# A change to a kernel

A Trainium2 kernel in Tile. Each change is traced through the code before it is run; then its result is given, and at the end why.

## The inputs

From the reference program:

~~~python
D_MODEL = 1024
BATCH = 1
SEQ = 512
DEPTH = 2
GRID_W = 64
CTX_LEN = 256
EPS = 1e-6
N_MOD = 6
HEAD_DIM = 64
N_Q_HEADS = D_MODEL // 128
N_KV_HEADS = N_Q_HEADS // 4
Q_GROUP = N_Q_HEADS // N_KV_HEADS
Q_W = N_Q_HEADS * HEAD_DIM
KV_W = N_KV_HEADS * HEAD_DIM
Q_BLOCK = 128
ROPE_THETA = 10000.0
ROPE_AXIS_DIM = HEAD_DIM // 2
ROPE_FREQS = ROPE_AXIS_DIM // 2
GMLP_CHUNK = 128
GMLP_GROUPS = 4
GMLP_WIDTH = D_MODEL // 2
GMLP_GROUP_W = GMLP_WIDTH // GMLP_GROUPS
GLA_HEADS = 4
GLA_QK_W = D_MODEL // 4
GLA_V_W = D_MODEL // 2
GLA_DK = GLA_QK_W // GLA_HEADS
GLA_DV = GLA_V_W // GLA_HEADS
GLA_RANK = 16
GLA_TAU = 16.0
GLA_CHUNK = 64
FFN_HIDDEN = 128 * ((8 * D_MODEL // 3 + 127) // 128)
CONV_WIDTH = 3
IN_SPLITS = (GMLP_WIDTH, GMLP_WIDTH, Q_W, KV_W, KV_W, GLA_QK_W, GLA_QK_W, GLA_V_W, GLA_RANK, GLA_RANK, GLA_V_W, D_MODEL, D_MODEL, D_MODEL)
IN_WIDTH = sum(IN_SPLITS)
kernel_name = "hybrid_gated_branch_diffusion_block"
~~~

The reference program's inputs, by name, type and shape:

~~~text
x: float32 [1, 512, 1024]
c: float32 [1, 1024]
ctx: float32 [1, 256, 1024]
c_ctx: float32 [1024]
w_ada: float32 [2, 1024, 6144]
b_ada: float32 [2, 6144]
norm1_g: float32 [2, 1024]
norm2_g: float32 [2, 1024]
w_in: float32 [2, 1024, 6432]
q_norm_g: float32 [2, 64]
k_norm_g: float32 [2, 64]
gmlp_norm_g: float32 [2, 512]
w_spatial: float32 [2, 4, 128, 128]
b_spatial: float32 [2, 4, 128]
w_alpha2: float32 [2, 2, 16, 256]
b_alpha: float32 [2, 2, 256]
gla_norm_g: float32 [2, 512]
w_br_a: float32 [2, 512, 1024]
w_br_b: float32 [2, 512, 1024]
w_br_c: float32 [2, 512, 1024]
w_out: float32 [2, 1024, 1024]
w_ffn_up: float32 [2, 1024, 5632]
conv_w: float32 [2, 3, 5632]
conv_b: float32 [2, 5632]
w_ffn_down: float32 [2, 2816, 1024]
final_norm_g: float32 [1024]
~~~

## The kernel

This version passes the check below.

~~~python
import math
from contextlib import ExitStack
import numpy as np
import concourse.bass as bass
import concourse.tile as tile
from concourse import mybir
from concourse._compat import with_exitstack
F32 = mybir.dt.float32
F32R = mybir.dt.float32r
I32 = mybir.dt.int32
AF = mybir.ActivationFunctionType
ALU = mybir.AluOpType
PSUM = bass.MemoryType.PSUM
P = 128
D = 1024
KT = 8
TX = 512
TC = 256
TA = TX + TC
EPS = 1e-6
HID = 2816
NH = HID // P
GELU_C = 0.7978845608028654
GELU_A = 0.044715
RS2 = 0.7071067811865476
SWAP = [(i + 16) % 32 for i in range(32)]
C_N1, C_N2, C_BADA, C_QG, C_QGP, C_KG, C_KGP, C_GMG, C_BAL, C_GLG, C_CW, C_CB = (
    0, 8, 16, 64, 65, 66, 67, 68, 72, 76, 80, 80 + 132)
C_LAYER = 80 + 132 + 44
C_FNG = 2 * C_LAYER
C_EPS = C_FNG + 8
C_EPS4 = C_EPS + 1
NCV = C_EPS + 2
FB_W = (416, 512, 256)
@with_exitstack
def hybrid_kernel(ctx: ExitStack, tc: tile.TileContext, A: dict, out: bass.AP):
    nc = tc.nc
    V, S, G, TE = nc.vector, nc.scalar, nc.gpsimd, nc.tensor
    cnt = [0]
    ph = ["init"]
    pace = [None, None]
    def opened(name, bufs=1, **kw):
        cm = tc.tile_pool(name=name, bufs=bufs, **kw)
        return cm, cm.__enter__()
    def close(cm):
        cm.__exit__(None, None, None)
    def T(pl, shape, tag, dt=F32, bufs=None):
        cnt[0] += 1
        return pl.tile(shape, dt, tag=tag, name=f"{ph[0]}__{tag}_{cnt[0]}", **({} if bufs is None else {"bufs": bufs}))
    cp = ctx.enter_context(tc.tile_pool(name="const", bufs=1))
    wp = ctx.enter_context(tc.tile_pool(name="w", bufs=1))
    tp = ctx.enter_context(tc.tile_pool(name="tmp", bufs=1))
    hp = ctx.enter_context(tc.tile_pool(name="h", bufs=1))
    def tmp(w=TA, dt=F32):
        return T(tp, [P, w], "t", dt, bufs=4)
    def ftmp(w=TA, dt=F32):
        return T(tp, [P, w], "f", dt, bufs=2)
    ident = T(cp, [P, P], "ident")
    G.dma_start(out=ident, in_=A["ident"])
    cv = T(cp, [P, NCV], "cv")
    G.dma_start(out=cv, in_=A["cvec"])
    ones = T(cp, [P, 3, P], "ones")
    G.dma_start(out=ones, in_=A["ones"])
    mods = [T(cp, [P, 48, 2], f"mods{l}") for l in range(2)]
    amod = T(cp, [P, 8, 2], "amod")
    def wload(src, n=D):
        raw = T(wp, [P, D], "wr", bufs=4)
        nc.sync.dma_start(out=raw[:, :n], in_=src)
        return raw
    def ada_load(pl, src, nb):
        w = T(pl, [P, D], "wa", bufs=nb)
        nc.sync.dma_start(out=w, in_=src)
        return w
    def ada_tile(pl, cond, l, j, nb=2):
        w = ada_load(pl, A["w_ada"][l, j], nb)
        for i in range(2):
            junk = T(pl, [P, D], "junk", dt=mybir.dt.bfloat16, bufs=1)
            V.scalar_tensor_tensor(junk, w, 1.0, cond[:, i, :], ALU.mult, ALU.mult, accum_out=mods[l][:, j, i:i + 1])
    def ada(pl, cond, l, chunks, nb=2):
        for ch in chunks:
            for kt in range(KT):
                old, ph[0] = ph[0], f"ada{l}"
                with tc.issue_after(pace[0].ins):
                    ada_tile(pl, cond, l, ch * 8 + kt, nb)
                    if kt == KT - 1:
                        ada_bias(l, ch)
                ph[0] = old
                yield
    def first_mod(psf, k):
        raw = ada_load(condp, A["w_ada0"][k], 6)
        ps = T(psf, [P, 512], "fb")
        for q in range(KT):
            TE.matmul(out=ps[0:2, 0:P], lhsT=condT[:, 0, q, :], rhs=raw[:, q * P:(q + 1) * P],
                      start=(q == 0), stop=(q == KT - 1))
        ada_tile(condp, cond, 0, 8 + k, 6)
        b = C_BADA
        m = mods[0]
        V.tensor_tensor(out=m[:, 8 + k, :], in0=m[:, 8 + k, :], in1=cv[:, b + 8 + k:b + 9 + k].to_broadcast([P, 2]), op=ALU.add)
        V.scalar_tensor_tensor(amod[:, k, :], m[:, 8 + k, :], 1.0, cv[:, C_N1 + k:C_N1 + k + 1].to_broadcast([P, 2]),
                               ALU.add, ALU.mult)
        shr = T(xin, [2, P], "shr", bufs=2)
        S.copy(out=shr, in_=ps[0:2, 0:P])
        yield
        TE.transpose(ps[:, 256:258], shr, ident[0:2, 0:2])
        V.tensor_tensor(out=m[:, k, :], in0=ps[:, 256:258], in1=cv[:, b + k:b + k + 1].to_broadcast([P, 2]), op=ALU.add)
        yield
    def ada_bias(l, ch):
        c0 = l * C_LAYER + C_BADA + ch * 8
        m = mods[l][:, ch * 8:ch * 8 + 8, :]
        V.tensor_tensor(out=m, in0=m, in1=cv[:, c0:c0 + 8].unsqueeze(2).to_broadcast([P, 8, 2]), op=ALU.add)
    def drain(gen, n=None):
        while n is None or n > 0:
            if next(gen, "end") == "end":
                return
            if n is not None:
                n -= 1
    def ranges(W):
        return [(0, 0, TX)] if W == TX else [(0, 0, TX), (1, TX, TA)]
    def colmm(ps, lhsT, rhs, W):
        for _, a, b in ranges(W):
            TE.matmul(out=ps[:, a:b], lhsT=lhsT, rhs=rhs[:, a:b], start=True, stop=True)
    def rstd_of(ps, n):
        y0 = tmp()
        S.activation(y0[:, :n], ps, AF.Abs_reciprocal_sqrt, bias=cv[:, C_EPS:C_EPS + 1])
        y2 = tmp()
        S.activation(y2[:, :n], y0[:, :n], AF.Square, scale=RS2)
        V.scalar_tensor_tensor(y2[:, :n], ps, EPS, y2[:, :n], ALU.add, ALU.mult)
        V.scalar_tensor_tensor(y0[:, :n], y2[:, :n], 1.5, y0[:, :n], ALU.subtract, ALU.mult, reverse0=True)
        return y0
    def acc_sq(ss, first, x):
        n = x.shape[-1]
        if first:
            S.activation(ss[:, :n], x, AF.Square)
        else:
            sq = tmp()
            S.activation(sq[:, :n], x, AF.Square)
            V.tensor_tensor(out=ss[:, :n], in0=ss[:, :n], in1=sq[:, :n], op=ALU.add)
    def norm_r(ss, n, psb, tag):
        ps = T(psb, [P, 512], tag)
        TE.matmul(out=ps[:, :n], lhsT=ones[:, 0, :], rhs=ss[:, :n], start=True, stop=True)
        return rstd_of(ps[:, :n], n)
    def htiles():
        return ([T(hp, [P, TA], "hh", F32R, bufs=8) for _ in range(KT)],
                [T(hp, [P, TA], "hl", F32R, bufs=8) for _ in range(KT)])
    def set_amod(l, gcol, scale_ch):
        c = l * C_LAYER + gcol
        V.scalar_tensor_tensor(amod, mods[l][:, scale_ch * 8:scale_ch * 8 + 8, :], 1.0,
                               cv[:, c:c + 8].unsqueeze(2).to_broadcast([P, 8, 2]), ALU.add, ALU.mult)
    def h_tile(l, x, k, rg, r, shift_ch, h):
        i, a, b = rg
        n = b - a
        t = tmp()
        sh = mods[l][:, shift_ch * 8 + k, i:i + 1]
        hi, lo = h[0][k][:, a:b], h[1][k][:, a:b]
        V.scalar_tensor_tensor(t[:, :n], x[:, a:b], amod[:, k, i:i + 1], r[:, :n], ALU.mult, ALU.mult)
        S.activation(hi, t[:, :n], AF.Identity, bias=sh)
        V.scalar_tensor_tensor(lo, t[:, :n], sh, hi.bitcast(F32), ALU.add, ALU.subtract)
    def split(hi, lo, src):
        S.copy(out=hi, in_=src)
        return V.tensor_tensor(out=lo, in0=src, in1=hi.bitcast(F32), op=ALU.subtract)
    def wsplit(raw, n):
        wh = T(wp, [P, 512], "wh", F32R, bufs=4)
        wl = T(wp, [P, 512], "wl", F32R, bufs=4)
        pace[1] = split(wh[:, :n], wl[:, :n], raw)
        return wh, wl
    def wsplits(raw, K):
        return [wsplit(raw[:, k0 * P:min(k0 + 4, K) * P], min(4, K - k0) * P) for k0 in range(0, K, 4)]
    def mm3(ps, w, k, K, hi, lo, rg):
        c = (k % 4) * P
        a_h, a_l = w[k // 4][0][:, c:c + P], w[k // 4][1][:, c:c + P]
        f, e = (k == 0), (k == K - 1)
        for _, a, b in rg:
            TE.matmul(out=ps[:, a:b], lhsT=a_h, rhs=hi[k][:, a:b], start=f, stop=False)
            TE.matmul(out=ps[:, a:b], lhsT=a_h, rhs=lo[k][:, a:b], start=False, stop=False)
        for _, a, b in rg:
            TE.matmul(out=ps[:, a:b], lhsT=a_l, rhs=hi[k][:, a:b], start=False, stop=e)
    def mtile_g(psb, raw, K, hi, lo, rg):
        ps = T(psb, [P, 1024], "big")
        if isinstance(rg, int):
            rg = ranges(rg)
        w = wsplits(raw, K)
        for k in range(K):
            mm3(ps, w, k, K, hi, lo, rg)
            if k % 2 == 1 and k < K - 1:
                yield
        return ps
    def mtile(*a):
        g = mtile_g(*a)
        while True:
            try:
                next(g)
            except StopIteration as e:
                return e.value
    def gelu2(dst, ps, t):
        S.activation(t, ps, AF.Square)
        V.scalar_tensor_tensor(t, t, 1.0 / GELU_A, ps, ALU.add, ALU.mult)
        S.activation(t, t, AF.Tanh, scale=GELU_C * GELU_A)
        V.scalar_tensor_tensor(dst, t, 1.0, ps, ALU.add, ALU.mult)
    spill, xsp = A["spill"], A["xsp"]
    ph[0] = "start"
    cond_cm, condp = opened("cond0")
    x_cm, xin = opened("xin")
    condT = T(xin, [P, 2, KT, 2], "condT")
    nc.sync.dma_start(out=condT[:, 0], in_=A["condT"])
    xres = []
    for k in range(KT):
        t = T(xin, [P, TA], "xin", bufs=8)
        nc.sync.dma_start(out=t, in_=A["xc"][:, k, :])
        xres.append(t)
    S.activation(condT[:, 1], condT[:, 0], AF.Tanh, scale=0.5)
    V.scalar_tensor_tensor(condT[:, 0], condT[:, 1], 1.0, condT[:, 0], ALU.add, ALU.mult)
    V.tensor_scalar(out=condT[:, 0], in0=condT[:, 0], scalar1=0.5, scalar2=None, op0=ALU.mult)
    h = htiles()
    psf_cm, psf = opened("psf0", bufs=8, space=PSUM)
    cond = T(condp, [P, 2, D], "cond")
    onef = T(xin, [P, P], "onef")
    G.memset(onef, 1.0)
    for i in range(2):
        for q0 in (0, 4):
            pc = T(psf, [P, 512], "fb")
            for q in range(q0, q0 + 4):
                dg = T(xin, [P, P], "dg", bufs=8)
                V.tensor_scalar(out=dg, in0=ident, scalar1=condT[:, 0, q, i:i + 1], scalar2=None, op0=ALU.mult)
                TE.matmul(out=pc[:, (q - q0) * P:(q - q0 + 1) * P], lhsT=onef, rhs=dg, start=True, stop=True)
            S.copy(out=cond[:, i, q0 * P:(q0 + 4) * P], in_=pc)
    nc.sync.dma_start(out=A["csp"], in_=cond[0:1])
    sss = [T(psf, [P, 512], "fb") for _ in range(2)]
    for k in range(KT):
        sq = tmp()
        S.activation(sq, xres[k], AF.Square)
        for i, a, b in ranges(TA):
            TE.matmul(out=sss[i][:, :b - a], lhsT=ones[:, 0, :], rhs=sq[:, a:b], start=(k == 0), stop=(k == KT - 1))
    rr = []
    for l in range(2):
        W = TA if l == 0 else TX
        ntx = 6 if l == 0 else 4
        lc = l * C_LAYER
        hh, hl = h
        ph[0] = f"L{l}fb"
        def h_next(k, rg):
            h_tile(l, xres[k], k, rg, rr[rg[0]], 0, h)
        vs_cm, vsp = opened("vst%d" % l, side="right")
        vst = [T(vsp, [P, 256], "vst", F32R, bufs=6) for _ in range(6)]
        qgs = T(vsp, [P, 2], "qgs")
        V.tensor_scalar(out=qgs, in0=cv[:, lc + C_QG:lc + C_QG + 2], scalar1=0.125, scalar2=None, op0=ALU.mult)
        gv_cm, gvp = opened("gv%d" % l, side="right")
        gv = [T(gvp, [P, 512], "gv", bufs=6) for _ in range(6)]
        atok = [T(gvp, [P, 32], "atok", bufs=6) for _ in range(6)]
        al_cm, alp = opened("al%d" % l, side="right")
        wsp = T(alp, [P, 4, P], "wsp")
        G.dma_start(out=wsp, in_=A["wsp"][l])
        bsp = T(alp, [P, 4, P], "bsp")
        G.dma_start(out=bsp, in_=A["bsp"][l])
        v2 = [T(alp, [P, 512], "v2", bufs=6) for _ in range(ntx)]
        ssv = T(alp, [P, 24], "ssv")
        def v_part(ps, tok):
            t = tmp()
            gelu2(v2[tok], ps, t[:, :512])
            for g in range(4):
                j = ftmp()
                S.activation(j[:, :P], v2[tok][:, g * P:(g + 1) * P], AF.Square,
                             accum_out=ssv[:, tok * 4 + g:tok * 4 + g + 1])
        if l == 1:
            psf_cm, psf = opened("psf1", bufs=8, space=PSUM)
        order = (0, 1, 2) if l == 0 else (1, 0, 2)
        for gi in order:
            n = FB_W[gi]
            toks = range(ntx if gi == 1 else 6)
            begin = gi == order[0]
            if begin and l == 0:
                ada0 = ada(condp, cond, 0, (2,), 6)
                rr = [rstd_of(sss[i][:, :b - a], b - a) for i, a, b in ranges(TA)]
                fm = [first_mod(psf, k) for k in range(KT)]
                next(fm[0])
                next(fm[1])
                next(fm[0])
            if gi == 2:
                for tk in toks:
                    a, b = tk * P, (tk + 1) * P
                    ps = T(psf, [P, 512], "fb")[:, :n]
                    for k in range(KT):
                        wh, wl = [w_[:, (k % 2) * n:(k % 2 + 1) * n] for w_ in w[k // 2]]
                        TE.matmul(out=ps, lhsT=hh[k][:, a:b], rhs=wh, start=(k == 0), stop=False)
                        TE.matmul(out=ps, lhsT=hh[k][:, a:b], rhs=wl, start=False, stop=False)
                        TE.matmul(out=ps, lhsT=hl[k][:, a:b], rhs=wh, start=False, stop=(k == 7))
                    if tk % 2:
                        S.copy(out=gv[tk][:, 256:512], in_=ps)
                    else:
                        V.tensor_copy(out=gv[tk][:, 256:512], in_=ps)
                continue
            pss = [T(psf, [P, 512], "fb")[:, :n] for _ in toks]
            for k in range(KT):
                if k % 2 == 0:
                    raw = wload(A["w_fb%d" % gi][l, :, k * n:(k + 2) * n], 2 * n)
                if begin and l == 0:
                    if k < 6:
                        next(fm[k + 2])
                    if k < 7:
                        next(fm[k + 1])
                    for rg in ranges(W):
                        h_next(k, rg)
                elif gi == 0 and l == 1:
                    h_next(k, (1, TX, TA))
                wh, wl = wsplit(raw[:, (k % 2) * n:(k % 2 + 1) * n], n)
                if begin and l == 1 and k == 4:
                    rr.append(norm_r(sss[1], TC, psf, "fb"))
                for tk in toks:
                    a, b = tk * P, (tk + 1) * P
                    TE.matmul(out=pss[tk], lhsT=hh[k][:, a:b], rhs=wh[:, :n], start=(k == 0), stop=False)
                    TE.matmul(out=pss[tk], lhsT=hh[k][:, a:b], rhs=wl[:, :n], start=False, stop=False)
                    TE.matmul(out=pss[tk], lhsT=hl[k][:, a:b], rhs=wh[:, :n], start=False, stop=(k == 7))
                pace[0] = pace[1]
                if l == 0 and gi == 1:
                    drain(ada0, 1)
                if l == 1 and k % 2 == 0:
                    drain(ada1, 1)
            if gi == 0:
                close(x_cm)
            if order.index(gi) == 1:
                w = []
                for k in range(0, KT, 4):
                    w += wsplits(wload(A["w_fb2"][l, :, k * FB_W[2]:(k + 4) * FB_W[2]]), KT)
            for tk in toks:
                ps = pss[tk]
                if gi == 0:
                    S.copy(out=atok[tk], in_=ps[:, 128:160])
                    v4 = vst[tk].rearrange("p (a b) -> p a b", b=64)
                    src = ps[:, 0:128].rearrange("p (a b) -> p a b", b=64)
                    split(v4[:, 0:4:3, :], v4[:, 1:3, :], src)
                    V.tensor_copy(out=gv[tk][:, 0:256], in_=ps[:, 160:416])
                else:
                    v_part(ps, tk)
        close(psf_cm)
        if l == 0:
            close(cond_cm)
        psb_cm, psb = opened("psb%d" % l, bufs=3, space=PSUM)
        psm_cm, psm = opened("psm%d" % l, bufs=2, space=PSUM)
        yp_cm, yp = opened("y%d" % l)
        def ytile():
            return T(yp, [P, W], "y", F32R, bufs=12), T(yp, [P, W], "y", F32R, bufs=12)
        ph[0] = f"L{l}gla"
        yc_h, yc_l = [], []
        gla_cm, gp = opened("gla%d" % l)
        a1T = T(gp, [32, TA], "a1T")
        w2 = T(gp, [32, 4, P], "w2")
        G.dma_start(out=w2, in_=A["w2"][l])
        amask = T(gp, [P, 2, P], "amask", I32)
        G.dma_start(out=amask, in_=A["amask"])
        smask = T(gp, [P, TA], "smask", mybir.dt.bfloat16)
        G.memset(smask, 1.0)
        G.memset(smask[:, ::64], 0.0)
        at = T(psb, [P, 1024], "big")
        for tk in range(6):
            TE.transpose(at[0:32, tk * P:(tk + 1) * P], atok[tk], ident)
        S.copy(out=a1T, in_=at[0:32, :TA])
        def gla_decay(pair):
            ep, em, dcs = [], [], []
            for hd in (2 * pair, 2 * pair + 1):
                pz = T(psb, [P, 1024], "big")
                colmm(pz, w2[:, hd, :], a1T, TA)
                ba = cv[:, lc + C_BAL + hd:lc + C_BAL + hd + 1]
                e_ = T(gp, [P, TA], "E+", bufs=3)
                z_ = T(gp, [P, TA], "E-", bufs=3)
                S.activation(e_, pz[:, :TA], AF.Abs, bias=ba)
                V.tensor_scalar(out=z_, in0=pz[:, :TA], scalar1=ba, scalar2=0.0, op0=ALU.add, op1=ALU.min)
                S.activation(e_, e_, AF.Exp, scale=-1.0)
                ep.append(e_)
                em.append(z_)
            for z_, e_ in zip(em, ep):
                S.activation(e_, e_, AF.Ln, bias=1.0)
            for z_, e_ in zip(em, ep):
                V.tensor_tensor(out=z_, in0=z_, in1=e_, op=ALU.subtract)
                V.tensor_tensor_scan(z_[0:64], smask[0:64], z_[0:64], 0.0, ALU.mult, ALU.add)
                V.tensor_tensor_scan(z_[64:128, ::-1], smask[64:128], z_[64:128, ::-1], 0.0, ALU.mult, ALU.add)
                S.activation(e_, z_, AF.Exp, scale=1.0 / 16)
                S.activation(z_, z_, AF.Exp, scale=-1.0 / 16)
                dec = T(gp, [P, 12], "dec", bufs=4)
                e3 = e_.rearrange("p (c j) -> p c j", j=64)
                V.tensor_copy(out=dec[0:64], in_=e3[0:64, :, 63])
                V.tensor_copy(out=dec[64:128], in_=e3[64:128, :, 0])
                dcs.append(dec)
            return ep, em, dcs
        first = gla_decay(0)
        ph[0] = f"L{l}gmlp"
        rv = T(alp, [P, 24], "rv")
        rw = T(alp, [P, 24], "rw")
        n4 = ntx * 4
        V.tensor_scalar(out=ssv[:, :n4], in0=ssv[:, :n4], scalar1=1.0 / P, scalar2=4 * EPS, op0=ALU.mult, op1=ALU.add)
        S.activation(rv[:, :n4], ssv[:, :n4], AF.Abs_reciprocal_sqrt)
        S.activation(rw[:, :n4], rv[:, :n4], AF.Square, scale=RS2)
        V.tensor_tensor(out=rw[:, :n4], in0=rw[:, :n4], in1=ssv[:, :n4], op=ALU.mult)
        V.scalar_tensor_tensor(rv[:, :n4], rw[:, :n4], 1.5, rv[:, :n4], ALU.subtract, ALU.mult, reverse0=True)
        for tk in range(ntx):
            V.tensor_tensor(out=v2[tk].rearrange("p (g c) -> p g c", c=P), in0=v2[tk].rearrange("p (g c) -> p g c", c=P),
                            in1=rv[:, tk * 4:tk * 4 + 4].unsqueeze(2).to_broadcast([P, 4, P]), op=ALU.mult)
        ya_h, ya_l = [], []
        def gmlp_u(g):
            pu = mtile(psb, wload(A["w_u"][l, g]), KT, hh, hl, W)
            u2 = tmp()
            t = tmp()
            gelu2(u2[:, :W], pu[:, :W], t[:, :W])
            return u2
        def gmlp_f(g, u2):
            pf = T(psb, [P, 1024], "big")
            for tk in range(ntx):
                TE.matmul(out=pf[:, tk * P:(tk + 1) * P], lhsT=v2[tk][:, g * P:(g + 1) * P], rhs=wsp[:, g, :],
                          start=True, stop=True)
            f = ftmp()
            V.scalar_tensor_tensor(f[:, :W].rearrange("p (n i) -> p n i", i=P), pf[:, :W].rearrange("p (n i) -> p n i", i=P),
                                   cv[:, lc + C_GMG + g:lc + C_GMG + g + 1],
                                   bsp[:, g, :].unsqueeze(1).to_broadcast([P, ntx, P]), ALU.mult, ALU.add)
            V.scalar_tensor_tensor(f[:, :W], f[:, :W], 0.5, u2[:, :W], ALU.mult, ALU.mult)
            hi, lo = ytile()
            split(hi, lo, f[:, :W])
            ya_h.append(hi)
            ya_l.append(lo)
        prev = None
        for g in range(4):
            u2 = gmlp_u(g)
            if prev is not None:
                gmlp_f(g - 1, prev)
            prev = u2
        gmlp_f(3, prev)
        close(al_cm)
        def merge(name, step, gate, yh, yl, mo=None, side=None):
            for m in range(8):
                if side is not None:
                    drain(*side)
                old, ph[0] = ph[0], f"L{l}{name}"
                pg = yield from mtile_g(psb, wload(A["w_g"][l, gate * 8 + m]), KT, hh, hl, W)
                ph[0] = f"L{l}{name}"
                th = ftmp()
                S.activation(th[:, :W], pg[:, :W], AF.Tanh, scale=0.5)
                ph[0] = old
                yield
                old, ph[0] = ph[0], f"L{l}{name}"
                if m % 2 == 0:
                    raw = wload(A["w_br"][l, gate * 4 + m // 2])
                py = mtile(psb, raw[:, (m % 2) * 512:(m % 2 + 1) * 512], 4, yh, yl, W)
                pace[0] = V.scalar_tensor_tensor(th[:, :W], th[:, :W], 1.0, py[:, :W], ALU.add, ALU.mult)
                if step > 0:
                    pv = T(mo[0], [P, W], "pv", bufs=1)
                    nc.sync.dma_start(out=pv[:, :W], in_=spill[m, :, :W])
                    V.tensor_tensor(out=th[:, :W], in0=th[:, :W], in1=pv[:, :W], op=ALU.add)
                if step < 2:
                    nc.sync.dma_start(out=spill[m, :, :W], in_=th[:, :W])
                else:
                    hi = T(mo[0], [P, W], "m", F32R, bufs=16)
                    lo = T(mo[0], [P, W], "m", F32R, bufs=16)
                    S.activation(hi, th[:, :W], AF.Identity, scale=0.5)
                    V.scalar_tensor_tensor(lo, th[:, :W], 0.5, hi.bitcast(F32), ALU.mult, ALU.subtract)
                    mo[1].append(hi)
                    mo[2].append(lo)
                ph[0] = old
                yield
        fill = merge("mga", 0, 0, ya_h, ya_l, None, None if l == 0 else (ada1, 1))
        ph[0] = f"L{l}gla"
        gb_cm, gb = opened("glb%d" % l, side="right")
        zb = []
        for i in range(2):
            z = T(gb, [P, 4, P], f"zb{i}")
            G.memset(z, 0.0)
            zb.append(z)
        def gla_pair(pair, dk):
            ep, em, dcs = dk
            pq = mtile(psb, wload(A["w_gq"][l, pair]), KT, hh, hl, W)
            qin, kin = ep, em
            for i in range(2):
                for d in range(2):
                    q_ = ep[i][d * 64:d * 64 + 64, :W]
                    V.scalar_tensor_tensor(q_, pq[i * 64:i * 64 + 64, :W], 0.125, q_, ALU.mult, ALU.mult)
            pk = mtile(psb, wload(A["w_gk"][l, pair]), KT, hh, hl, TA)
            kst = []
            for i in range(2):
                for d in range(2):
                    k_ = em[i][d * 64:d * 64 + 64]
                    V.tensor_tensor(out=k_, in0=pk[i * 64:i * 64 + 64, :TA], in1=k_, op=ALU.mult)
                ks = tmp()
                V.tensor_tensor(out=ks.rearrange("p (c j) -> p c j", j=64),
                                in0=kin[i].rearrange("p (c j) -> p c j", j=64),
                                in1=dcs[i].unsqueeze(2).to_broadcast([P, 12, 64]), op=ALU.mult)
                kst.append(ks)
            yield
            kt_, sl, am_ = [], [], [[], []]
            def attend(i):
                for t0, t1 in ((0, 4), (4, 6))[:len(ranges(W))]:
                    n_ = t1 - t0
                    for d in range(2):
                        pa = T(psm, [P, 512], "sm")
                        for tk in range(t0, t1):
                            a, b = tk * P, (tk + 1) * P
                            TE.matmul(out=pa[:, (tk - t0) * P:(tk - t0 + 1) * P],
                                      lhsT=kin[i][d * 64:d * 64 + 64, a:b], rhs=qin[i][d * 64:d * 64 + 64, a:b],
                                      start=True, stop=True)
                        V.copy_predicated(zb[d][:, :n_, :], amask[:, d, :].unsqueeze(1).to_broadcast([P, n_, P]),
                                          pa[:, :n_ * P].rearrange("p (t i) -> p t i", i=P))
                    am = T(gb, [P, n_, P], f"am{t0}", bufs=2)
                    V.tensor_tensor(out=am, in0=zb[0][:, :n_, :], in1=zb[1][:, :n_, :], op=ALU.add)
                    am_[i] += [am[:, j, :] for j in range(n_)]
            for i in range(2):
                pt = T(psb, [P, 1024], "big")
                for tk in range(6):
                    TE.transpose(pt[:, tk * P:(tk + 1) * P], kst[i][:, tk * P:(tk + 1) * P], ident)
                ktok = T(gb, [P, TA], "ktok", bufs=2)
                S.copy(out=ktok, in_=pt[:, :TA])
                kt_.append(ktok)
                sall = T(gb, [P, 12, P], "sall", bufs=2)
                G.memset(sall[0:64, 8, :], 0.0)
                G.memset(sall[64:128, 11, :], 0.0)
                sl.append(sall)
            attend(0)
            yield
            def useg(i, cs_):
                ho = (2 * pair + i) * P
                pu = []
                for par in range(2):
                    pb = T(psm, [P, 512], "sm")
                    for n_, c in enumerate(cs_[par::2]):
                        TE.matmul(out=pb[:, n_ * P:(n_ + 1) * P],
                                  lhsT=kt_[i][par * 64:par * 64 + 64, (c // 2) * P:(c // 2 + 1) * P],
                                  rhs=gv[c // 2][par * 64:par * 64 + 64, ho:ho + P], start=True, stop=True)
                    pu.append(pb)
                return pu
            def step(i, pu, c0, r0, c, cn):
                n_ = (c - c0) // 2
                V.scalar_tensor_tensor(sl[i][r0:r0 + 64, cn, :], sl[i][r0:r0 + 64, c, :], dcs[i][r0:r0 + 64, c:c + 1],
                                       pu[c % 2][r0:r0 + 64, n_ * P:(n_ + 1) * P], ALU.mult, ALU.add)
            def ctx_states(i):
                pu = useg(i, [8, 9, 10, 11])
                for c, cn, c_, cn_ in ((8, 9, 11, 10), (9, 10, 10, 9), (10, 11, 9, 8), (11, 0, 8, 7)):
                    step(i, pu, 8, 0, c, cn)
                    step(i, pu, 8, 64, c_, cn_)
            def x_states(i):
                pu = useg(i, list(range(8)))
                for j in range(7):
                    step(i, pu, 0, 0, j, j + 1)
                    step(i, pu, 0, 64, 7 - j, 6 - j)
            def outp(i):
                hd = 2 * pair + i
                ho = hd * P
                po = T(psb, [P, 1024], "big")
                for tk in range(ntx):
                    TE.matmul(out=po[:, tk * P:(tk + 1) * P], lhsT=gv[tk][:, ho:ho + P], rhs=am_[i][tk],
                              start=True, stop=False)
                    for cc in range(2):
                        c = 2 * tk + cc
                        TE.matmul(out=po[:, c * 64:c * 64 + 64], lhsT=sl[i][:, c, :],
                                  rhs=qin[i][:, c * 64:c * 64 + 64], start=False, stop=(cc == 1))
                sq = tmp()
                S.activation(sq[:, :W], po[:, :W], AF.Square)
                o_s = qin[i]
                V.tensor_scalar(out=o_s[:, :W], in0=po[:, :W], scalar1=cv[:, lc + C_GLG + hd:lc + C_GLG + hd + 1],
                                scalar2=None, op0=ALU.mult)
                return sq
            def onorm(i, sq):
                p2 = T(psb, [P, 1024], "big")
                colmm(p2, ones[:, 2, :], sq, W)
                r = rstd_of(p2[:, :W], W)
                V.tensor_tensor(out=qin[i][:, :W], in0=qin[i][:, :W], in1=r[:, :W], op=ALU.mult)
            def ogate(i):
                hd = 2 * pair + i
                pr = mtile(psb, wload(A["w_r"][l, hd]), KT, hh, hl, W)
                o_s, th = qin[i], kin[i]
                S.activation(th[:, :W], pr[:, :W], AF.Tanh, scale=0.5)
                V.scalar_tensor_tensor(th[:, :W], th[:, :W], 1.0, pr[:, :W], ALU.add, ALU.mult)
                V.scalar_tensor_tensor(o_s[:, :W], o_s[:, :W], 0.5, th[:, :W], ALU.mult, ALU.mult)
                hi, lo = ytile()
                split(hi, lo, o_s[:, :W])
                yc_h.append(hi)
                yc_l.append(lo)
            ctx_states(0)
            yield
            attend(1)
            x_states(0)
            yield
            ctx_states(1)
            yield
            sq0 = outp(0)
            x_states(1)
            yield
            onorm(0, sq0)
            sq1 = outp(1)
            ogate(0)
            onorm(1, sq1)
            ogate(1)
        for pair in range(2):
            dk = first if pair == 0 else gla_decay(1)
            if pair == 1:
                drain(fill, 4)
            for _ in gla_pair(pair, dk):
                drain(fill, 4)
        drain(fill)
        close(gla_cm)
        close(gb_cm)
        close(gv_cm)
        ph[0] = f"L{l}att"
        yb_h, yb_l = [], []
        att_cm, ap = opened("att%d" % l)
        pre_cm, pp = opened("attp%d" % l)
        cs = T(pp, [P, 2, TX], "cs")
        nc.sync.dma_start(out=cs, in_=A["cs"])
        def qk_rope(ps, W_, g, gp_):
            sq = tmp()
            S.activation(sq[:, :W_], ps[:, :W_], AF.Square)
            sh = tmp()
            V.stream_shuffle(sh[:, :TX], ps[:, :TX], SWAP)
            qn = T(pp, [P, TA], "qn", bufs=2)
            V.scalar_tensor_tensor(qn[:, :TX], ps[:, :TX], g, cs[:, 0, :], ALU.mult, ALU.mult)
            if W_ > TX:
                V.tensor_scalar(out=qn[:, TX:W_], in0=ps[:, TX:W_], scalar1=g, scalar2=None, op0=ALU.mult)
            V.scalar_tensor_tensor(sh[:, :TX], sh[:, :TX], gp_, cs[:, 1, :], ALU.mult, ALU.mult)
            V.tensor_tensor(out=qn[:, :TX], in0=qn[:, :TX], in1=sh[:, :TX], op=ALU.add)
            return qn, sq
        def qk_norm(qn, sq, W_):
            p2 = T(psb, [P, 1024], "big")
            colmm(p2, ones[:, 1, :], sq, W_)
            r = rstd_of(p2[:, :W_], W_)
            V.tensor_tensor(out=qn[:, :W_], in0=qn[:, :W_], in1=r[:, :W_], op=ALU.mult)
        khh = [T(ap, [P, TA], f"khh{i}", F32R) for i in range(2)]
        kl = T(ap, [P, TA], "kl", F32R)
        qst = {}
        def kstack(kn):
            for i in range(2):
                kk, r = khh[i], slice(i * 64, i * 64 + 64)
                for d in range(2):
                    S.copy(out=kk[d * 64:d * 64 + 64], in_=kn[r])
                V.tensor_tensor(out=kl[r], in0=kn[r], in1=kk[r].bitcast(F32), op=ALU.subtract)
        def qstack(t, qn):
            for i in range(2):
                qs = T(ap, [P, W], "qs", F32R, bufs=8)
                r0, r1 = i * 64, 64 - i * 64
                S.copy(out=qs[r0:r0 + 64], in_=qn[r0:r0 + 64, :W])
                V.tensor_tensor(out=qs[r1:r1 + 64], in0=qn[r0:r0 + 64, :W], in1=qs[r0:r0 + 64].bitcast(F32),
                                op=ALU.subtract)
                qst[t, i] = qs
        fill = merge("mgc", 1, 2, yc_h, yc_l, (ap,))
        pend = None
        for t in range(-1, 4):
            if t < 0:
                ps = mtile(psb, wload(A["w_k"][l]), KT, hh, hl, TA)
                now = qk_rope(ps, TA, cv[:, lc + C_KG:lc + C_KG + 1], cv[:, lc + C_KGP:lc + C_KGP + 1])
            else:
                ps = mtile(psb, wload(A["w_q"][l, t]), KT, hh, hl, W)
                now = qk_rope(ps, W, qgs[:, 0:1], qgs[:, 1:2])
            if pend is not None:
                qk_norm(pend[0], pend[1], TA if t == 0 else W)
                if t == 0:
                    kstack(pend[0])
                else:
                    qstack(t - 1, pend[0])
            pend = now
        drain(fill, 4)
        qk_norm(pend[0], pend[1], W)
        qstack(3, pend[0])
        close(pre_cm)
        drain(fill, 4)
        run_cm, rp = opened("attr%d" % l)
        units = [(t, i, qt) for t in range(4) for i in range(2) for qt in range(ntx)]
        ys, prs, pts = {}, {}, {}
        def keys(qt):
            return [(0, TX), (TX, TA)] if qt < 4 else [(TX, TA)]
        def scores(u):
            t, i, qt = u
            r0, q0 = i * 64, qt * P
            kr = keys(qt)
            c0 = kr[0][0]
            qs = qst[t, i]
            ps = T(psb, [P, 1024], "big")
            for a, b in kr:
                TE.matmul(out=ps[:, a:b], lhsT=qs[:, q0:q0 + P], rhs=khh[i][:, a:b], start=True, stop=False)
                TE.matmul(out=ps[:, a:b], lhsT=qs[r0:r0 + 64, q0:q0 + P], rhs=kl[r0:r0 + 64, a:b], start=False, stop=True)
            st = T(rp, [P, 4], "st", bufs=4)
            V.reduce_max(out=st[:, 0:1], in_=ps[:, c0:TA], axis=mybir.AxisListType.X, negate=True)
            pr = T(rp, [P, TA], "pr", bufs=2)
            S.activation(pr[:, c0:TA], ps[:, c0:TA], AF.Exp, bias=st[:, 0:1], accum_out=st[:, 1:2])
            V.reciprocal(out=st[:, 2:3], in_=st[:, 1:2])
            V.tensor_scalar(out=pr[:, c0:TA], in0=pr[:, c0:TA], scalar1=st[:, 2:3], scalar2=None, op0=ALU.mult)
            prs[u] = pr
        def turn(u):
            t, i, qt = u
            k0, qq = keys(qt)[0][0] // P, qt % 2
            if qq == 0:
                pts[t, i, qt // 2] = (T(rp, [P, 6, 256], "pt", F32R, bufs=4), T(rp, [P, 6, 256], "pt", F32R, bufs=4))
            pth, ptl = pts[t, i, qt // 2]
            pr = prs.pop(u)
            for ka in range(k0, 6, 3) if k0 == 0 else (k0,):
                kb = min(ka + 3, 6)
                pt = T(psm, [P, 512], "sm")
                for kt in range(ka, kb):
                    TE.transpose(pt[:, (kt - ka) * P:(kt - ka + 1) * P], pr[:, kt * P:(kt + 1) * P], ident)
                src = pt[:, :(kb - ka) * P].rearrange("p (k q) -> p k q", q=P)
                split(pth[:, ka:kb, qq * P:(qq + 1) * P], ptl[:, ka:kb, qq * P:(qq + 1) * P], src)
        def weigh(u):
            t, i, qt = u
            qh = qt // 2
            k0 = keys(qt)[0][0] // P
            r0, r1 = i * 64, 64 - i * 64
            pth, ptl = pts.pop((t, i, qh))
            pv = T(psm, [P, 512], "sm")
            for kt in range(k0, 6):
                vv = vst[kt][:, i * P:(i + 1) * P]
                TE.matmul(out=pv[:, :256], lhsT=vv, rhs=pth[:, kt, :], start=(kt == k0), stop=False)
                TE.matmul(out=pv[:, :256], lhsT=vv, rhs=ptl[:, kt, :], start=False, stop=(kt == 5))
            if t not in ys:
                ys[t] = T(rp, [P, W], "yraw", bufs=1)
            y = ys[t]
            yo = T(rp, [P, 256], "yo", bufs=1)
            S.copy(out=yo[r0:r0 + 64], in_=pv[r1:r1 + 64, :256])
            V.tensor_tensor(out=y[r0:r0 + 64, qh * 256:qh * 256 + 256], in0=pv[r0:r0 + 64, :256],
                            in1=yo[r0:r0 + 64], op=ALU.add)
            if i == 1 and qt == ntx - 1:
                hi, lo = ytile()
                split(hi, lo, y)
                yb_h.append(hi)
                yb_l.append(lo)
        nu = len(units)
        due = 0.0
        for s in range(nu + 4):
            if s < nu:
                scores(units[s])
            if 0 <= s - 2 < nu:
                turn(units[s - 2])
            if s < nu:
                due += 40 / nu
                while due >= 1.0:
                    drain(fill, 1)
                    due -= 1.0
            if 0 <= s - 4 < nu and units[s - 4][2] % 2 == 1:
                weigh(units[s - 4])
        drain(fill)
        close(run_cm)
        close(att_cm)
        close(vs_cm)
        if l == 0:
            cond_cm, condp = opened("cond1", side="right")
            cond = T(condp, [P, 2, D], "cond")
            nc.sync.dma_start(out=cond, in_=A["csp"][0].partition_broadcast(P))
            ada0 = ada(condp, cond, 0, (4, 3, 5))
            ada1 = ada(condp, cond, 1, (1, 0, 2, 4, 3, 5))
        ph[0] = f"L{l}mgb"
        mp_cm, mp = opened("m%d" % l, side="right")
        mh, ml = [], []
        for _ in merge("mgb", 2, 1, yb_h, yb_l, (mp, mh, ml), (ada0, 2) if l == 0 else (ada1, 1)):
            pass
        close(yp_cm)
        ph[0] = f"L{l}wo"
        x_cm, xpool = opened("x%d" % l)
        xm = [T(xpool, [P, W], "x", bufs=8) for _ in range(KT)]
        rgs = ranges(TA) if l == 0 else [(0, 0, 256), (0, 256, 512)]
        set_amod(l, C_N2, 4)
        h = htiles()
        def resid(m, ps, rg, gate_ch, x0):
            i, a, b = rg
            pace[0] = V.scalar_tensor_tensor(xm[m][:, a:b], ps[:, a:b], mods[l][:, gate_ch * 8 + m, i:i + 1], x0, ALU.mult, ALU.add)
        rr = []
        def two_parts(src, K, ah, al, done, ll, shift_ch):
            sss = [T(xpool, [P, TX], "ss", bufs=2) for _ in rgs]
            kept = {}
            for n_, rg in enumerate(rgs):
                for x_, m in enumerate(range(KT) if n_ == 0 else (7, 6, 0, 1, 2, 3, 4, 5)):
                    w = kept.pop(m, None) or wsplits(wload(src(m), K * P), K)
                    if n_ == 0 and m >= 6:
                        kept[m] = w
                    ps = T(psb, [P, 1024], "big")
                    for k in range(K):
                        mm3(ps, w, k, K, ah, al, [rg])
                    done(n_, rg, m, ps)
                    acc_sq(sss[n_], x_ == 0, xm[m][:, rg[1]:rg[2]])
                    if n_ == 1 and x_ == 1:
                        rr[:] = [norm_r(sss[0], rgs[0][2] - rgs[0][1], psm, "sm")]
                    if n_ == 1 and 2 <= x_ < 6:
                        for k in (2 * x_ - 4, 2 * x_ - 3):
                            if ll is None:
                                final(rgs[0], rr[0], k)
                            else:
                                h_tile(ll, xm[k], k, rgs[0], rr[0], shift_ch, h)
            return sss[1]
        def wo_done(n_, rg, m, ps):
            _, a, b = rg
            x0 = ftmp()
            nc.sync.dma_start(out=x0[:, a:b], in_=A["xc"][:, m, a:b] if l == 0 else xsp[m, :, a:b])
            resid(m, ps, rg, 2, x0[:, a:b])
        ss1 = two_parts(lambda m: A["w_o"][l, m], KT, mh, ml, wo_done, l, 3)
        close(mp_cm)
        ph[0] = f"L{l}ffn"
        ff_cm, fp = opened("ffn%d" % l, side="right")
        acts = {}
        def up_half(j, half, pu=None):
            jj = half * NH + j
            if pu is None:
                pu = mtile(psb, wload(A["w_up"][l, jj]), KT, h[0], h[1], W)
            ac = T(fp, [P, W], "ac", bufs=4)
            cwt = [cv[:, lc + C_CW + tap * 44 + jj:lc + C_CW + tap * 44 + jj + 1] for tap in range(3)]
            S.activation(ac, pu[:, :W], AF.Identity, bias=cv[:, lc + C_CB + jj:lc + C_CB + jj + 1], scale=cwt[1])
            for _, a, b in ranges(W):
                V.scalar_tensor_tensor(ac[:, a + 1:b], pu[:, a:b - 1], cwt[0], ac[:, a + 1:b], ALU.mult, ALU.add)
                pace[0] = V.scalar_tensor_tensor(ac[:, a:b - 1], pu[:, a + 1:b], cwt[2], ac[:, a:b - 1], ALU.mult, ALU.add)
            return ac
        def up(j):
            pus = [None, None]
            if j == 0:
                pus = [T(psb, [P, 1024], "big") for _ in range(2)]
                ws = [wsplits(wload(A["w_up"][l, half * NH]), KT) for half in range(2)]
                for n_, rg in enumerate(rgs):
                    for i in range(2):
                        for k in range(KT):
                            mm3(pus[i], ws[i], k, KT, h[0], h[1], [rg])
                        if n_ == 0 and i == 0:
                            rr.append(norm_r(ss1, rgs[1][2] - rgs[1][1], psm, "sm"))
                            for k in range(KT):
                                h_tile(l, xm[k], k, rgs[1], rr[1], 3, h)
            g_ = up_half(j, 0, pus[0])
            v_ = up_half(j, 1, pus[1])
            th = ftmp()
            S.activation(th[:, :W], g_, AF.Tanh, scale=0.5)
            V.scalar_tensor_tensor(th[:, :W], th[:, :W], 1.0, g_, ALU.add, ALU.mult)
            V.scalar_tensor_tensor(th[:, :W], th[:, :W], 0.5, v_, ALU.mult, ALU.mult)
            hi = T(fp, [P, W], "act", F32R, bufs=18)
            lo = T(fp, [P, W], "act", F32R, bufs=18)
            split(hi, lo, th[:, :W])
            acts[j] = (hi, lo)
            drain(ada0 if l == 0 else ada1, 1)
        groups = [(0, 8), (8, 16), (16, 22)]
        for gi, (g0, g1) in enumerate(groups):
            for j in range(g0, g1):
                if j not in acts:
                    up(j)
            if g1 < NH:
                up(g1)
            ah = [acts[j][0] for j in range(g0, g1)]
            al = [acts[j][1] for j in range(g0, g1)]
            last = g1 == NH
            if last and l == 0:
                h = htiles()
                set_amod(1, C_N1, 1)
            def final(rg, r, k):
                _, a, b = rg
                x_ = xm[k][:, a:b]
                V.scalar_tensor_tensor(x_, x_, cv[:, C_FNG + k:C_FNG + k + 1], r[:, :b - a], ALU.mult, ALU.mult)
                nc.sync.dma_start(out=out[:, k, a:b], in_=x_)
            def down_done(n_, rg, m, ps):
                resid(m, ps, rg, 5, xm[m][:, rg[1]:rg[2]])
                if l == 0 and n_ == 0:
                    nc.sync.dma_start(out=xsp[m], in_=xm[m][:, :TX])
            if last:
                ss1 = two_parts(lambda m: A["w_dn"][l, m, :, g0 * P:g1 * P], g1 - g0, ah, al, down_done,
                                1 if l == 0 else None, 0)
                continue
            for m in range(KT):
                raw = wload(A["w_dn"][l, m, :, g0 * P:g1 * P], (g1 - g0) * P)
                ps = mtile(psb, raw, g1 - g0, ah, al, W)
                for rg in ranges(W):
                    resid(m, ps, rg, 5, xm[m][:, rg[1]:rg[2]])
                if l == 0:
                    drain(ada1, 1)
        if l == 0:
            sss = [None, ss1]
            xres = xm
        else:
            rr.append(norm_r(ss1, 256, psm, "sm"))
            for k in range(KT):
                final(rgs[1], rr[1], k)
        close(ff_cm)
        if l == 1:
            close(cond_cm)
            close(x_cm)
        close(psm_cm)
        close(psb_cm)
def _mt(w):
    L, K, M = w.shape
    return np.ascontiguousarray(
        w.reshape(L, K // P, P, M // P, P).transpose(0, 3, 2, 1, 4).reshape(L, M // P, P, K))
def _pc(v):
    return v.reshape(-1, P).T
def _layout(I):
    I = {k: np.asarray(v) for k, v in I.items()}
    L = 2
    f32 = np.float32
    A = {}
    xc = np.concatenate([I["x"][0], I["ctx"][0]], axis=0)
    A["xc"] = np.ascontiguousarray(xc.T.reshape(KT, P, TA).transpose(1, 0, 2))
    wa = I["w_ada"]
    A["w_ada0"] = _mt(wa[:1, :, :D])[0]
    cT = np.stack([I["c"].reshape(D), I["c_ctx"].reshape(D)], axis=1)
    A["condT"] = np.ascontiguousarray(cT.reshape(KT, P, 2).transpose(1, 0, 2))
    A["w_ada"] = np.ascontiguousarray(wa.transpose(0, 2, 1).reshape(L, 48, P, D))
    w = I["w_in"]
    o = np.cumsum([0, 512, 512, 512, 128, 128, 256, 256, 512, 16, 16, 512, 1024, 1024, 1024])
    u, v, q, k, vv, gq, gk, gv, af, ab, r, ga, gb, gc = [w[:, :, o[i]:o[i + 1]] for i in range(14)]
    groups = [np.concatenate([vv, af, ab, gv[:, :, :256]], axis=2), v, gv[:, :, 256:]]
    for i, g in enumerate(groups):
        n = g.shape[2]
        A["w_fb%d" % i] = np.ascontiguousarray(g.reshape(L, KT, P, n).transpose(0, 2, 1, 3).reshape(L, P, KT * n))
    A["w_u"], A["w_k"], A["w_gq"], A["w_gk"], A["w_r"] = _mt(u), _mt(k)[:, 0], _mt(gq), _mt(gk), _mt(r)
    A["w_k"] = np.ascontiguousarray(A["w_k"])
    perm = np.concatenate([np.concatenate([np.arange(t * 64, t * 64 + 64), np.arange((t + 4) * 64, (t + 4) * 64 + 64)])
                           for t in range(4)])
    A["w_q"] = _mt(q[:, :, perm])
    A["w_g"] = np.concatenate([_mt(ga), _mt(gb), _mt(gc)], axis=1)
    br = []
    for name in ("w_br_a", "w_br_b", "w_br_c"):
        b = I[name]
        if name == "w_br_b":
            b = b[:, perm, :]
        t = _mt(b)
        br.append(t.reshape(L, 4, 2, P, 512).transpose(0, 1, 3, 2, 4).reshape(L, 4, P, 1024))
    A["w_br"] = np.ascontiguousarray(np.concatenate(br, axis=1))
    A["w_o"], A["w_up"], A["w_dn"] = _mt(I["w_out"]), _mt(I["w_ffn_up"]), _mt(I["w_ffn_down"])
    A["wsp"] = np.ascontiguousarray(I["w_spatial"].transpose(0, 3, 1, 2))
    A["bsp"] = np.ascontiguousarray(np.broadcast_to(I["b_spatial"][:, None], (L, P, 4, P)))
    w2 = np.zeros((L, 32, 4, P), f32)
    a2 = I["w_alpha2"].reshape(L, 2, 16, 4, 64)
    w2[:, 0:16, :, 0:64] = a2[:, 0]
    w2[:, 16:32, :, 64:128] = a2[:, 1]
    A["w2"] = w2
    cols = []
    sw = np.arange(64).reshape(2, 2, 16)[:, ::-1].reshape(64)
    for l in range(L):
        cols += [_pc(I["norm1_g"][l]), _pc(I["norm2_g"][l]), _pc(I["b_ada"][l])]
        for n in ("q_norm_g", "k_norm_g"):
            g = I[n][l]
            cols += [np.tile(g, 2)[:, None], np.tile(g[sw], 2)[:, None]]
        cols.append(_pc(I["gmlp_norm_g"][l]))
        ba = I["b_alpha"][l].reshape(2, 4, 64)
        cols.append(np.concatenate([ba[0].T, ba[1].T], axis=0))
        cols.append(_pc(I["gla_norm_g"][l]))
        for t in range(3):
            cols.append(_pc(I["conv_w"][l, t]))
        cols.append(_pc(I["conv_b"][l]))
    cols.append(_pc(I["final_norm_g"]))
    cols += [np.full((P, 1), EPS, f32), np.full((P, 1), 4 * EPS, f32)]
    A["cvec"] = np.ascontiguousarray(np.concatenate(cols, axis=1).astype(f32, copy=False))
    A["ident"] = np.eye(P, dtype=f32)
    bd = np.zeros((P, P), f32)
    bd[:64, :64] = 1.0 / 64
    bd[64:, 64:] = 1.0 / 64
    A["ones"] = np.ascontiguousarray(np.stack([np.full((P, P), 1.0 / D, f32), bd, np.full((P, P), 1.0 / P, f32)], axis=1))
    t = np.arange(TX)
    inv = (f32(10000.0) ** (-np.arange(16, dtype=f32) / f32(16))).astype(f32)
    d = np.arange(64)
    pos = np.where((d < 32)[:, None], (t // 64)[None], (t % 64)[None]).astype(f32)
    ang = (pos * inv[d % 16][:, None]).astype(f32)
    sgn = np.where(d % 32 < 16, f32(-1), f32(1))[:, None]
    A["cs"] = np.ascontiguousarray(np.stack([np.tile(np.cos(ang), (2, 1)), np.tile(np.sin(ang) * sgn, (2, 1))],
                                            axis=1).astype(f32))
    j = np.arange(P)[:, None]
    i = np.arange(P)[None]
    same = (j // 64) == (i // 64)
    A["amask"] = np.ascontiguousarray(np.stack([same & (j <= i), same & (j >= i)], axis=1).astype(np.int32))
    return A
def kernel(**inputs):
    import concourse.bacc as _bacc
    from concourse.bass_utils import run_bass_kernel_spmd as _run
    arrays = _layout(inputs)
    nc = _bacc.Bacc("TRN2", target_bir_lowering=False, num_devices=1, dynamic_dma_scratch_size=8192)
    A = {}
    for n, a in arrays.items():
        A[n] = nc.dram_tensor(n, a.shape, mybir.dt.from_np(a.dtype), kind="ExternalInput").ap()
    A["spill"] = nc.dram_tensor("spill", (KT, P, TA), F32, kind="Internal").ap()
    A["csp"] = nc.dram_tensor("csp", (1, 2, D), F32, kind="Internal").ap()
    A["xsp"] = nc.dram_tensor("xsp", (KT, P, TX), F32, kind="Internal").ap()
    o = nc.dram_tensor("outT", (P, KT, TX), F32, kind="ExternalOutput").ap()
    with tile.TileContext(nc) as tc:
        with tc.manual_schedule(engines={mybir.EngineType.PE}):
            hybrid_kernel(tc, A, o)
    r = _run(nc, [arrays], core_ids=[0])
    y = r.results[0]["outT"]
    return np.ascontiguousarray(y.transpose(2, 1, 0).reshape(1, TX, D))
~~~

## The check

Each version is built for the chip and then run in the instruction-level simulator with its race detector on. The run must end, and the outputs must be finite and agree with the reference within bounds. A version can fail by a data race, a semaphore race, a deadlock, NaN or inf, wrong values, a read of memory that it has not written, or a refusal by the build. The simulator fills memory that was never written with NaN and refuses most reads of bytes that still belong to an earlier tile. Tile gives a tile its slot at its first write; tiles of one tag take their slots in the order in which the code first writes them, while other ready work may be reordered; a deadlock over slots is found when the kernel is built. The race detector takes semaphore waits and drains, with what follows from them, as order. Queue order serves between TensorE's matmuls and transposes, except in the row-tile case below; on another engine it does not order a compute instruction's write after an earlier compute instruction's read, whatever the distance. It also counts as data races, when nothing orders them, two engines on one PSUM bank and 32-partition quadrant, reads included; two matmuls from different row tiles of one tiling mode into one bank and quadrant; and two Pool instructions in which different Q7 cores both read or both write the same 16 partitions, the cores being counted from each operand's start partition. A wait on an engine's compute instruction covers its earlier compute instructions. Most reads of SBUF or PSUM bytes last written under another tensor's name are refused, padding included.

## Change 1, to the kernel above

~~~diff
--- before.py
+++ after.py
@@ -422,10 +422,8 @@
             prev = u2
         gmlp_f(3, prev)
         close(al_cm)
-        def merge(name, step, gate, yh, yl, mo=None, side=None):
+        def merge(name, step, gate, yh, yl, mo):
             for m in range(8):
-                if side is not None:
-                    drain(*side)
                 old, ph[0] = ph[0], f"L{l}{name}"
                 pg = yield from mtile_g(psb, wload(A["w_g"][l, gate * 8 + m]), KT, hh, hl, W)
                 ph[0] = f"L{l}{name}"
@@ -436,6 +434,8 @@
                 old, ph[0] = ph[0], f"L{l}{name}"
                 if m % 2 == 0:
                     raw = wload(A["w_br"][l, gate * 4 + m // 2])
+                if len(mo) > 3:
+                    drain(*mo[3])
                 py = mtile(psb, raw[:, (m % 2) * 512:(m % 2 + 1) * 512], 4, yh, yl, W)
                 pace[0] = V.scalar_tensor_tensor(th[:, :W], th[:, :W], 1.0, py[:, :W], ALU.add, ALU.mult)
                 if step > 0:
@@ -453,7 +453,7 @@
                     mo[2].append(lo)
                 ph[0] = old
                 yield
-        fill = merge("mga", 0, 0, ya_h, ya_l, None, None if l == 0 else (ada1, 1))
+        fill = merge("mga", 0, 0, ya_h, ya_l, () if l == 0 else (None, None, None, (ada1, 1)))
         ph[0] = f"L{l}gla"
         gb_cm, gb = opened("glb%d" % l, side="right")
         zb = []
@@ -588,7 +588,7 @@
             if pair == 1:
                 drain(fill, 4)
             for _ in gla_pair(pair, dk):
-                drain(fill, 4)
+                drain(fill, 3)
         drain(fill)
         close(gla_cm)
         close(gb_cm)
@@ -715,15 +715,18 @@
                 yb_l.append(lo)
         nu = len(units)
         due = 0.0
+        mo = []
+        fill_b = merge("mgb", 2, 1, yb_h, yb_l, mo)
         for s in range(nu + 4):
             if s < nu:
                 scores(units[s])
             if 0 <= s - 2 < nu:
                 turn(units[s - 2])
             if s < nu:
-                due += 40 / nu
+                due += 36 / nu
                 while due >= 1.0:
-                    drain(fill, 1)
+                    if next(fill, "end") == "end":
+                        drain(fill_b, 1)
                     due -= 1.0
             if 0 <= s - 4 < nu and units[s - 4][2] % 2 == 1:
                 weigh(units[s - 4])
@@ -740,8 +743,8 @@
         ph[0] = f"L{l}mgb"
         mp_cm, mp = opened("m%d" % l, side="right")
         mh, ml = [], []
-        for _ in merge("mgb", 2, 1, yb_h, yb_l, (mp, mh, ml), (ada0, 2) if l == 0 else (ada1, 1)):
-            pass
+        mo += [mp, mh, ml, (ada0, 2) if l == 0 else (ada1, 1)]
+        drain(fill_b)
         close(yp_cm)
         ph[0] = f"L{l}wo"
         x_cm, xpool = opened("x%d" % l)
~~~

### Trace

1. Hunks in order.
- `merge` signature: `side` goes and `mo` becomes required; the drain at the top of each `m` goes.
- `if len(mo) > 3: drain(*mo[3])` now stands after the `w_br` load and before the `py` mtile.
- mga call: `mo` is `()` for l=0 and `(None, None, None, (ada1, 1))` for l=1.
- GLA loop: 3 fill steps per yield instead of 4. Tags touched: `big`, `wh`, `wl`, `wr`, `f`, and for l=1 also `wa` and `junk`.
- Attention loop: `mo = []`, and `fill_b` is created over `yb_h`, `yb_l`. The budget is 36, and once `fill` ends a step goes to `fill_b`.
- After attention: `mo` receives four entries, then `drain(fill_b)`.

2. Yields of one `merge`. In `mtile_g` with K=8, `if k % 2 == 1 and k < K - 1: yield` fires at k=1, 3, 5. One yield follows the tanh and one ends the `m`. That is 5 per m and 40 in all. The `py` mtile swallows its own yields.

3. Can `fill_b` reach `py` for m=0 while `yb_h` is short and `mo` empty? `mgc` receives `drain(fill, 4)` twice before the loop, so 32 of its 40 yields remain. For l=0, nu = 4·2·6 = 48 and `due += 36 / nu` adds 0.75. For l=1, nu = 32 and it adds 1.125. Both are exact in binary, so exactly 36 steps run in each layer. Steps 1 to 32 meet live yields. Step 33 finishes `fill`, returns "end" and makes the first `fill_b` step. Steps 34 to 36 get "end" again from the exhausted generator and make the second to fourth. `fill_b` stops at k=1, 3, 5 and then at the yield after the tanh. The fifth step would read `yh[0]` and `mo[0]`; it occurs only in `drain(fill_b)`, after `mo += [...]`. There is no slack, but the count is exact.

4. At the resume, `yh` is the same list object as `yb_h`. Its fourth entry is appended in `weigh` at t=3, i=1, qt=ntx-1. That unit's weigh happens at s = nu+3, the last trip of `range(nu + 4)`. All four are present, and `py` with K=4 indexes 0 to 3.

5. What does `fill_b` hold across the pool closings? `th = ftmp()` is in `tp`, its `ps` is in `psb`, and weights are in `wp`. None of these is closed by `close(run_cm)`, `close(att_cm)` or `close(vs_cm)`. Tag `f` has 2 slots. Between the tanh and its use, `ada` uses only `wa` and `junk`, and `weigh` uses `pv`, `yraw`, `yo` and y tiles. No other `ftmp()` arises. `hh`, `hl` are still the current h, since `h = htiles()` comes after `drain(fill_b)`.

6. `mo` shapes. `mgc` passes `(ap,)`, length 1: no drain, and `mo[0]` serves `pv`. mga for l=0 passes `()`: step 0 never reads `mo[0]`, since `if step > 0` is false and `if step < 2` goes to the spill store. mga for l=1 has length 4 and drains. mgb has `mp, mh, ml, (ada0, 2)` or `(ada1, 1)`. All m from 0 drain, because m=0 reaches that line after the append.

7. Are modulation values written before they are read? mgb at l=0 still takes 8·2 = 16 tiles of `(4, 3, 5)`. That completes chunks 4 and 3 with their `ada_bias`, before `set_amod(l, C_N2, 4)` and the shift-3 reads. For l=1 the 8 and 8 drains are unchanged in number. The move only shifts them behind the gate matmuls of the same m. `issue_after(pace[0].ins)` points at an earlier VectorE instruction in every case, so the edge runs forward and no cycle forms.

8. The spill. mgb reads `spill[m]` into `pv` only after resuming, when every mgc store has been traced. DRAM accesses through these tiles are tracked, and m=0's early part does not touch `spill`.

9. GLA step count. `gla_pair` yields 6 times. Pair 0 gives cumulative 3, 6, 9, 12, 15, 18. The `drain(fill, 4)` for pair 1 gives 22, then 25, 28, 31, 34, 37, 40. `drain(fill)` ends it. Nothing is skipped.

10. Do the new parking points starve slots? Positions modulo 5 are 3, 1, 4, 2, 0, 3 for pair 0, then 2, and 0, 3, 1, 4, 2, 0. PE keeps code order, so a parked gate tile holds one of three `big` slots until the next fill step.
- Pair 0's last segment runs at position 3. `onorm(0)`, `outp(1)`, `ogate(0)`, `onorm(1)`, `ogate(1)` and two `pz` share two `big` slots. Each is drained by ACT or VectorE readers that need only earlier matmuls, so each slot returns before the next is needed.
- In that segment the parked gate still needs its second `wh`/`wl` pair (k=6, 7). Three of four slots serve the two ogate mtiles at two pairs each. The fourth pair waits on the first ogate matmuls, which precede it in PE order.
- Would slots have to come back in strict rotation? Slots come from a free pool, and the old attention loop already parked a `big` tile over several `scores` allocations, so only the count matters.

11. Position 1 needs both weight pairs kept. It occurs before `ctx_states(0)` in pair 0 and before `attend(1)`/`x_states(0)` in pair 1. Neither calls `mtile`. Position 2 before `gla_pair(1)` keeps one pair while `pq` and `pk` use three slots in turn: the same arithmetic as step 10.

12. Position 3 before pair 0's `attend(0)` segment: two `pt` tiles take the two remaining `big` slots, each read by `S.copy(out=ktok, ...)`. `sm` is not used by the fill. Position 4 holds `th` only, and no GLA code calls `ftmp()`. The raw `w_br` tile kept from even to odd m takes one of four `wr` slots, leaving three for loads that are split promptly.

13. PSUM: no tile changes shape. Each gate group opens with `start` and stays in its own two-bank `big` tile, so a parked accumulation shares no bank with `scores` or `po`. The Trainium skill's PSUM page says a `first_mm` clears bits only in its own bank and written quadrants, so other tiles' starts leave the parked sum alone.

14. Weighing: no new operand type, pool or space appears. The riskiest access is the early mgb gate, closed by 32 + 4 = 36 exact steps and by `mo += [...]` ahead of `drain(fill_b)`. Next is a slot cycle in pair 0's tail, closed by the free pool and PE order. The forecast is a pass.

Verdict before the run: it passes the check (chance of passing: 92 in 100).

### Result

The version passed the check.

## Why change 1 passed

A near version deadlocked:

~~~text
DeadlockException: Deadlock detected!
Tile L0att__y_984_5505 (needed by I-5507, InstTensorCopy from kernel.py::159) is waiting for a slot of tag 'y' of pool 'y0' (bufs=12); all of that tag's slots are held by L0gla__y_558_3273, L0gla__y_559_3274, L0gla__y_569_3349, L0gla__y_570_3350, L0mga__y_438_2348, L0mga__y_439_2349, L0mga__y_449_2424, L0mga__y_450_2425, L0mgc__y_783_4530, L0mgc__y_784_4531, L0mgc__y_889_5035, L0mgc__y_890_5036.
Tile L0att__yraw_1004_5602 (needed by I-5605, InstTensorTensor from kernel.py::709) is waiting for a slot of tag 'yraw' of pool 'attr0' (bufs=1); all of that tag's slots are held by L0mgc__yraw_904_5108.
[cut]
~~~

From that version to this one:

~~~diff
--- before.py
+++ after.py
@@ -423,8 +423,6 @@
         gmlp_f(3, prev)
         close(al_cm)
-        def merge(name, step, gate, yh, yl, mo=None, side=None):
+        def merge(name, step, gate, yh, yl, mo):
             for m in range(8):
-                if side is not None:
-                    drain(*side)
                 old, ph[0] = ph[0], f"L{l}{name}"
                 pg = yield from mtile_g(psb, wload(A["w_g"][l, gate * 8 + m]), KT, hh, hl, W)
@@ -437,4 +435,6 @@
                 if m % 2 == 0:
                     raw = wload(A["w_br"][l, gate * 4 + m // 2])
+                if len(mo) > 3:
+                    drain(*mo[3])
                 py = mtile(psb, raw[:, (m % 2) * 512:(m % 2 + 1) * 512], 4, yh, yl, W)
                 pace[0] = V.scalar_tensor_tensor(th[:, :W], th[:, :W], 1.0, py[:, :W], ALU.add, ALU.mult)
@@ -454,5 +454,5 @@
                 ph[0] = old
                 yield
-        fill = merge("mga", 0, 0, ya_h, ya_l, None, None if l == 0 else (ada1, 1))
+        fill = merge("mga", 0, 0, ya_h, ya_l, () if l == 0 else (None, None, None, (ada1, 1)))
         ph[0] = f"L{l}gla"
         gb_cm, gb = opened("glb%d" % l, side="right")
@@ -716,4 +716,6 @@
         nu = len(units)
         due = 0.0
+        mo = []
+        fill_b = merge("mgb", 2, 1, yb_h, yb_l, mo)
         for s in range(nu + 4):
             if s < nu:
@@ -722,7 +724,8 @@
                 turn(units[s - 2])
             if s < nu:
-                due += 32 / nu
+                due += 36 / nu
                 while due >= 1.0:
-                    drain(fill, 1)
+                    if next(fill, "end") == "end":
+                        drain(fill_b, 1)
                     due -= 1.0
             if 0 <= s - 4 < nu and units[s - 4][2] % 2 == 1:
@@ -741,6 +744,6 @@
         mp_cm, mp = opened("m%d" % l, side="right")
         mh, ml = [], []
-        for _ in merge("mgb", 2, 1, yb_h, yb_l, (mp, mh, ml), (ada0, 2) if l == 0 else (ada1, 1)):
-            pass
+        mo += [mp, mh, ml, (ada0, 2) if l == 0 else (ada1, 1)]
+        drain(fill_b)
         close(yp_cm)
         ph[0] = f"L{l}wo"
~~~

The tightest place is the attention loop's pace in layer 0. `y` has 12 slots. Eight hold the gla outputs that `mgc` still reads, and the pairs for t=0 and t=1 take the other four. The pair for t=2, written in `weigh` at s=39, needs the gla tiles back. Their last reader is the `py` mtile of m=7, traced in loop step 32 (8 of the 40 yields are spent before the loop).

With `due += 36 / nu` and nu=48, step 32 falls at s=42. In the near version `due += 32 / nu` puts it at s=47 or later.

TensorE keeps code order, and from s=41 the t=3 `weigh` needs `yraw` (`bufs=1`), still held for the t=2 split. Its `pv` likely keeps one of two `sm` slots. The `pv` of s=43 likely keeps the other, behind the single `yo`. The transposes in `turn` at s=44 then cannot start, and `py` stands behind them. At 36, `py` comes before them.

The message names the cycle's two ends: twelve `y` holders, and `yraw` waiting. The old 40 put step 32 at s=38. Steps 33 to 36 go to `fill_b` through `if next(fill, "end") == "end":` and stop before `yh[0]` and `mo[0]`. The rule, slots plus kept TensorE order, comes from the code and the message.

On a chip. No chip run of this version is shown, and a pass in the simulator leaves that open.

The trace in hindsight. The forecast was right, but the trace never counted the `y`, `yraw` or `yo` slots, where the near version died. Step 3 decided its verdict: 32 remaining yields, 36 exact steps and four `fill_b` steps recount correctly. That closes the early `yh[0]` and `mo[0]` reads, but not how late `mgc` may finish. Step 14 put a slot cycle in pair 0's tail next in risk and gave no slot count for attention. Steps 2, 4, 7 and 9 recount correctly: 5 yields per m, last weigh at s = nu+3, 16 tiles, fill at 40.

Step 10 rested partly on a free-pool argument drawn from the passing code. The pass settles its doubt about GLA slots and step 5's about the parked gate.

To carry over. When a change alters how many generator steps are interleaved per loop trip under kept TensorE order, compute the trip at which the last reader of each full tag is traced. Compare it with the trip at which a waiting tile blocks the next matmul through single- or double-slot tags.
